# A change to a kernel

A Trainium2 kernel in raw Bass. Each change is traced through the code before it is run; then its result is given, and at the end why.

## The inputs

From the reference program:

~~~python
D_MODEL = 1024
BATCH = 1
SEQ = 1024
DEPTH = 2
N_A_LAYERS = DEPTH // 2
N_B_LAYERS = DEPTH - N_A_LAYERS
POOL_WINDOWS = (2, 4, 8, 16)
N_POOL_GROUPS = len(POOL_WINDOWS)
POOL_GROUP = D_MODEL // N_POOL_GROUPS
HEAD_DIM = 64
N_HEADS = D_MODEL // HEAD_DIM
N_KV_HEADS = 4
GQA_GROUP = N_HEADS // N_KV_HEADS
WINDOW = 128
BLOCK = 128
ROPE_THETA = 10000.0
D_FF = ((8 * D_MODEL + 3 * 256 - 1) // (3 * 256)) * 256
PLE_DIM = 256
RMS_EPS = 1e-6
NEG_INF = -1e30
kernel_name = "yoco_pool_swa_sink_hybrid"
_drawn_inputs = setup_inputs
def setup_inputs(seed: int = 0) -> dict:
    key = jax.random.key(seed)
    ks = jax.random.split(key, 20)
    f32 = jnp.float32
    def nrm(k, shape, fan_in):
        return jax.random.normal(k, shape, f32) * (fan_in ** -0.5)
    def gain(k, shape):
        return 1.0 + 0.05 * jax.random.normal(k, shape, f32)
    return {
        "x": jax.random.normal(ks[0], (BATCH, SEQ, D_MODEL), f32),
        "p": jax.random.normal(ks[1], (DEPTH, BATCH, SEQ, PLE_DIM), f32),
        "mix_pre_g": gain(ks[2], (DEPTH, D_MODEL)),
        "mix_post_g": gain(ks[3], (DEPTH, D_MODEL)),
        "ffn_pre_g": gain(ks[4], (DEPTH, D_MODEL)),
        "ffn_post_g": gain(ks[5], (DEPTH, D_MODEL)),
        "pool_w": nrm(ks[6], (N_A_LAYERS, N_POOL_GROUPS, POOL_GROUP, POOL_GROUP), POOL_GROUP),
        "pool_scale": 1.0 + 0.1 * jax.random.normal(ks[7], (N_A_LAYERS, D_MODEL), f32),
        "kv_norm_g": gain(ks[8], (D_MODEL,)),
        "w_k": nrm(ks[9], (D_MODEL, N_KV_HEADS * HEAD_DIM), D_MODEL),
        "w_v": nrm(ks[10], (D_MODEL, N_KV_HEADS * HEAD_DIM), D_MODEL),
        "w_q": nrm(ks[11], (N_B_LAYERS, D_MODEL, N_HEADS * HEAD_DIM), D_MODEL),
        "w_o": nrm(ks[12], (N_B_LAYERS, N_HEADS * HEAD_DIM, D_MODEL), N_HEADS * HEAD_DIM),
        "sinks": 0.5 * jax.random.normal(ks[13], (N_B_LAYERS, N_HEADS), f32),
        "w_ff_gate": nrm(ks[14], (DEPTH, D_MODEL, D_FF), D_MODEL),
        "w_ff_up": nrm(ks[15], (DEPTH, D_MODEL, D_FF), D_MODEL),
        "w_ff_down": nrm(ks[16], (DEPTH, D_FF, D_MODEL), D_FF),
        "ple_norm_g": gain(ks[17], (DEPTH, D_MODEL)),
        "w_ple_gate": nrm(ks[18], (DEPTH, D_MODEL, D_MODEL), D_MODEL),
        "w_ple_proj": nrm(ks[19], (DEPTH, PLE_DIM, D_MODEL), PLE_DIM),
    }
def setup_inputs(seed=0):
    import zlib
    import numpy as np
    out = dict(_drawn_inputs(seed))
    spreads = {}
    factors = {'sinks': 8.0, 'ple_norm_g': 6.444}
    for name, (base, spread) in spreads.items():
        noise = np.random.default_rng([zlib.crc32(name.encode()), seed]).standard_normal(out[name].shape)
        drawn = base * np.exp(spread * noise) if base else spread * noise
        out[name] = __import__('jax').numpy.asarray(drawn.astype(out[name].dtype))
    for name, factor in factors.items():
        out[name] = (out[name] * factor).astype(out[name].dtype)
    return out
~~~

## The kernel

This version passes the check below. Parts that the changes do not touch are left out, as marked.

~~~python
from contextlib import ExitStack
import numpy as np
import concourse.bass as bass
from concourse import mybir
P = 128
F32 = mybir.dt.float32
F32R = mybir.dt.float32r
BF16 = mybir.dt.bfloat16
ALU = mybir.AluOpType
ACT = mybir.ActivationFunctionType
AX = mybir.AxisListType
D = 1024
# ... lines 13 to 15 left out
KD = D // P
HALF = 512
# ... lines 18 to 35 left out
    first, inner, before = [], [], []
# ... lines 37 to 61 left out
def trunk(nc, I, out):
    ctx = ExitStack()
    with ctx:
# ... lines 65 to 84 left out
            def free(self, e, i):
                return free(self.base[e] + i)
        def sb(name, shape, dt=F32):
            return ctx.enter_context(nc.sbuf_tensor(name, shape, dt))
        def region(name, elements, *uses):
            views = {}
            for use in uses:
                with ExitStack() as inner:
                    for n, shape, dt in use:
                        views[n] = inner.enter_context(nc.sbuf_tensor(n, shape, dt))
            sb(name, [P, elements])
            return views
        ident = sb("ident", [P, P])
        small = sb("small", [P, 64])
        sinks = sb("sinks_row", [P, HEADS])
        def weights(name, shape):
            return [(name + "_hi", shape, F32R), (name + "_lo", shape, F32R)]
        H_VIEWS = region("H_or_query_weights", TILES * D, [("H", [P, TILES * D], F32)],
                         weights("w_q0", [P, KD, GROUP]) + weights("w_q1", [P, KD, GROUP]))
        H = H_VIEWS["H"]
        KIB = 256
        placed_at = []
        def at(kib, *tensors):
            placed_at.append(kib)
# ... lines 109 to 115 stand in the diff
                      ("tmp", [P, D], F32)),
                   at(0, ("b11_hi", PIECES, F32R), ("b11_lo", PIECES, F32R), ("t3_lo", PIECES, F32R)),
                   at(16, ("t3_raw", PIECES, F32)),
                   at(24, ("a11_hi", FORM, F32R), ("a11_lo", FORM, F32R), ("a12_hi", FORM, F32R), ("a12_lo", FORM, F32R),
                      ("m7", [P, HALF], F32), ("d_s4_hi", [P, 2 * P], F32R), ("d_s4_lo", [P, 2 * P], F32R),
                      ("t1_hi", PIECES, F32R), ("t2_hi", PIECES, F32R), ("t3_hi", PIECES, F32R), ("t4_hi", PIECES, F32R),
                      ("wd_hi", [P, 7, HALF], F32R), ("wd_lo", [P, 7, HALF], F32R), ("d_ab_hi", [P, 4, 2 * P], F32R),
                      ("b21_hi", PIECES, F32R), ("b21_lo", PIECES, F32R), ("b22_hi", PIECES, F32R), ("b22_lo", PIECES, F32R),
                      ("t1_lo", PIECES, F32R), ("t4_lo", PIECES, F32R), ("t2_lo", PIECES, F32R),
                      ("s2_hi", FORM, F32R), ("s2_lo", FORM, F32R), ("a22_hi", FORM, F32R), ("a22_lo", FORM, F32R),
                      ("s1_hi", FORM, F32R), ("s1_lo", FORM, F32R), ("s3_hi", FORM, F32R), ("s3_lo", FORM, F32R),
                      ("d_ab_lo", [P, 4, 2 * P], F32R), ("d_ac_hi", [P, 2, 2 * P], F32R), ("d_ac_lo", [P, 2, 2 * P], F32R),
                      ("s4_hi", FORM, F32R), ("s4_lo", FORM, F32R), ("a21_raw", FORM, F32)),
                   at(184, *[(n, [P, HEADS], F32) for n in ("sums", "sink_exp", "sinks_placed", "recip", "sums_placed")]),
                   at(26, ("a11_raw", FORM, F32)), at(30, ("a12_raw", FORM, F32)), at(35, ("d_s4_raw", [P, 2 * P], F32)),
                   at(82, ("wd_raw", [P, 7, HALF], F32)), at(158, ("s2_raw", FORM, F32)), at(162, ("a22_raw", FORM, F32)),
                   at(166, ("s1_raw", FORM, F32)), at(170, ("s3_raw", FORM, F32)), at(172, ("d_ab_raw", [P, 4, 2 * P], F32)),
                   at(178, ("d_ac_raw", [P, 2, 2 * P], F32)), at(182, ("s4_raw", FORM, F32)),
                   at(62, ("e_s4_hi", [P, 2 * P], F32R), ("e_s4_lo", [P, 2 * P], F32R), ("e_ac_hi", [P, 2, 2 * P], F32R),
                      ("e_ac_lo", [P, 2, 2 * P], F32R)),
                   at(63, ("e_s4_raw", [P, 2 * P], F32)), at(66, ("e_ac_raw", [P, 2, 2 * P], F32)),
                   at(24, ("up0_last", [P, HALF], F32)),
                   at(156, ("e_ab_hi", [P, 4, 2 * P], F32R), ("e_ab_lo", [P, 4, 2 * P], F32R)),
                   at(160, ("e_ab_raw", [P, 4, 2 * P], F32)),
                   at(24, ("o_first_hi", [P, KD, P], F32R), ("o_first_lo", [P, KD, P], F32R)),
                   at(132, ("t1_raw", PIECES, F32), ("t4_raw", PIECES, F32), ("t2_raw", PIECES, F32)),
                   at(160, ("o_junk", [P, D], F32)),
                   at(96, ("late_junk", [P, D], F32)), at(28, ("ffn_junk", [P, D], F32)),
                   at(36, *weights("w_pool", [P, KD, GROUP]), ("band_first", [P, 4, P], F32), ("band_inner", [P, 4, P], F32),
                      ("band_before", [P, 4, LONGEST], F32), ("scale_row", [P, D], F32), ("pool_gain", [P, D], F32),
                      ("squares", [P, 2, D], F32), ("pool_xn0", [P, D], F32), ("pool_xn1", [P, D], F32),
                      ("pool_raw0", [P, D], F32), ("pool_raw1", [P, D], F32)),
                   at(92, ("pool_junk", [P, 2, D], F32)),
                   at(164, *weights("xt0", [P, KD, P]), *weights("xt1", [P, KD, P])),
                   at(36, ("w_ple_gate_hi", [P, KD, D], F32R), *weights("w_ple_proj", [P, 2, D]),
                      *weights("pT0", [P, 2, P]), *weights("pT1", [P, 2, P]),
                      ("p_raw0", [P, 2, P], F32), ("p_raw1", [P, 2, P], F32)),
                   at(100, ("w_ple_gate_lo", [P, KD, D], F32R)),
                   at(132, *[(f"back{j}", [P, D], F32) for j in range(TILES)]),
                   at(132, *weights("w_kv", [P, KD, 2 * GROUP])),
                   at(100, ("kT", [P, TILES + 1, KV_HEADS, P], F32), ("V", [P, TILES + 1, GROUP], F32),
                      ("mask", [P, 2, 2 * P], F32),
                      ("cos", [P, TILES, 32], F32), ("sin", [P, TILES, 32], F32)),
                   at(36, *weights("x_turned", [P, TILES, KD, P])), at(36, *weights("w_o", [P, KD, D])),
                   at(132, ("qo", [P, TILES, D], F32)),
                   at(164, *[(f"probs{g}", [P, D], F32) for g in range(KV_HEADS)]),
                   at(180, ("post_gain", [P, D], F32)), at(92, ("ple_sig", [P, 2, HALF], F32)),
                   at(180, ("k_rot", [P, KV_HEADS, 2, HEAD], F32), ("rope_a", [P, 256], F32), ("rope_b", [P, 256], F32)),
                   at(180, ("pt1", [P, KD, P], F32)), at(180, ("q_raw", [P, 2, HALF], F32)),
                   at(24, ("turned_cos", [P, SEQ], F32), ("turned_sin", [P, SEQ], F32)))
        A = B = DD = E = Z
        raw = [Z[f"raw{i}"] for i in range(SLOTS)]
        pool_raw, pool_xn = [Z["pool_raw0"], Z["pool_raw1"]], [Z["pool_xn0"], Z["pool_xn1"]]
        xn, tmp = [Z["xn0"], Z["xn1"]], Z["tmp"]
        xt_hi, xt_lo = [DD["xt0_hi"], DD["xt1_hi"]], [DD["xt0_lo"], DD["xt1_lo"]]
        post_gain = E["post_gain"]
        kT, V = B["kT"], B["V"]
        qo = B["qo"]
        ssum, mean, rstd = [[small[:, 2 * n + p:2 * n + p + 1] for p in range(2)] for n in range(3)]
        ssum2, mean2, rstd2 = [[small[:, 6 + 2 * n + p:7 + 2 * n + p] for p in range(2)] for n in range(3)]
        minus_half, eps = small[:, 12:13], small[:, 13:14]
        neg_row_max = [small[:, 16 + 4 * p:20 + 4 * p] for p in range(2)]
        neg_sinks = small[:, 44:60]
        neg_max = [small[:, 24 + 4 * p:28 + 4 * p] for p in range(2)]
        sink_gap = [small[:, 32 + 4 * p:36 + 4 * p] for p in range(2)]
        sums = Z["sums"]
        sink_exp = Z["sink_exp"]
        sinks_placed = Z["sinks_placed"]
        recip = Z["recip"]
        placed = Z["sums_placed"]
        ps = ctx.enter_context(nc.psum_tensor("ps", [P, 8, HALF], F32))
        def banks(b, n=2):
            return ps[:, b:b + n, :].rearrange("p b c -> p (b c)")
        spill = nc.dram_tensor("residual_spill", (2, P, TILES * D), F32, kind="Internal").ap()
        units = []
# ... lines 191 to 194 left out
        BASE, n = {}, 0
        for name, count in (("ple0", 10), ("kv", 4), ("mask", 1), ("q", 8), ("o", 8), ("ple1", 10)):
            BASE[name] = n
# ... lines 198 to 202 left out
        w_ready = sem("weights_ready")
# ... lines 204 to 210 left out
        def load_unit(sp, base, j, src, g=0):
            if not isinstance(g, int) or base + j + 6 * g >= SLOTS:
                sp.wait_ge(w_ready, base + j + 6 * g - SLOTS + 1)
            slot = raw[(base + j) % SLOTS]
            sp.dma_start(shape_of(src, slot), src).then_inc(loaded(base, j)[0], 16)
        def cut_hi(act, base, j, dst, g=0, columns=slice(0, D)):
            s, value = loaded(base, j, g)
            act.wait_ge(s, value)
            act.activation(dst, shape_of(dst, raw[(base + j) % SLOTS][:, columns]), ACT.Copy).then_inc(hi_done, 1)
        def cut_lo(dve, base, j, dst_hi, dst_lo, g=0):
            dve.wait_ge(hi_done, base + j + 6 * g + 1)
            dve.tensor_tensor(dst_lo, shape_of(dst_lo, raw[(base + j) % SLOTS]), dst_hi.bitcast(F32),
                              ALU.subtract).then_inc(w_ready, 1)
        def cut_hi_scaled(act, base, j, dst, columns):
# ... lines 225 to 227 left out
            for n, scale in enumerate(columns):
                last = act.activation(dst[:, n, :], raw[(base + j) % SLOTS][:, n * width:(n + 1) * width], ACT.Copy,
                                      scale=scale)
            last.then_inc(hi_done, 1)
        def cut_lo_scaled(dve, base, j, dst_hi, dst_lo, columns):
# ... lines 233 to 238 left out
            last.then_inc(w_ready, 1)
# ... lines 240 to 255 left out
        S = {}
# ... lines 257 to 282 left out
        def normed(dve, s, i, p, row=gain, xn=xn):
# ... lines 284 to 297 left out
        def turned_hi(act, s, i, p, dst):
# ... lines 299 to 301 left out
            act.activation(dst, banks(0).rearrange("p (k c) -> p k c", k=KD), ACT.Copy).then_inc(s["hi"][p], 1)
# ... lines 303 to 310 left out
        def staggered(eng, parts, before=(), after=(), head=True, tail=True, unrolled=False):
# ... lines 312 to 376 left out
        def fn_normed(dve, L, i, p):
# ... lines 378 to 380 left out
            dve.scalar_tensor_tensor(out=tmp[:, :], in0=H[:, tile(i, p)], scalar=rstd_f, in1=gain[:, :],
                                     op0=ALU.mult, op1=ALU.mult).then_inc(FN["xn"], 1)
        def fn_turn(pe, L, i, p):
# ... lines 384 to 389 left out
            for k in range(KD):
                last = pe.transpose(banks(6)[:, k * P:(k + 1) * P], tmp[:, k * P:(k + 1) * P], ident[:, :])
# ... lines 392 to 397 left out
        def fn_raw(act, L, i, p):
            n = 2 * i + p
            act.wait_ge(FN["turned"], done(TILES * L + n))
            if n < 4:
                act.activation(piece(t_raw[1], n), ps[:, 6, :], ACT.Copy)
                act.activation(piece(t_raw[4], n), ps[:, 7, :], ACT.Copy).then_inc(FN["raw"], 1)
            else:
                act.activation(piece(t_raw[3], n - 4), ps[:, 6, :], ACT.Copy)
                act.activation(piece(xb["b22"][0], n - 4), ps[:, 7, :], ACT.Copy).then_inc(FN["hi"], 1)
        def fn_hi(act, L, i, p):
            n = 2 * i + p
            if n < 4:
                act.wait_ge(FN["raw"], 1 + 4 * L + n + 1)
                act.activation(piece(xb["b11"][0], n), piece(t_raw[1], n), ACT.Copy)
                act.activation(piece(xb["b21"][0], n), piece(t_raw[4], n), ACT.Copy).then_inc(FN["hi"], 1)
# ... lines 413 to 454 left out
        gain_columns = {name: [gain[:, 8 * n + k:8 * n + k + 1] for k in range(KD)] for n, name in enumerate(("kv", "q"))}
        def column_load(eng, name, src):
            n = ("kv", "q").index(name)
            eng.dma_start(gain[:, 8 * n:8 * n + 8], src.rearrange("(k p) -> p k", p=P), allow_slow_non_contiguous=True).then_inc(gain_loaded, 16)
        GAIN = {"ffn0": 1, "ple0": 2, "kv": 3, "q": 4, "ffn1": 5, "ple1": 6}
        POSTG = {"pool": 1, "ffn0": 2, "o": 3, "ffn1": 4}
# ... lines 461 to 487 left out
        def pool_normed(act, i, p):
# ... lines 489 to 494 left out
            act.activation(pool_xn[p][:, :], H[:, tile(i, p)], ACT.Copy, scale=rstd[p]).then_inc(s["xn"][p], 1)
# ... lines 496 to 499 left out
        m7, up0_last, act_late = Z["m7"], Z["up0_last"], ACT_LATE
# ... lines 501 to 577 left out
        def ffn_load(sp, name, source, L, g, t):
            w = I["w_ff_gate" if source[1] == "1" else "w_ff_up"][L].rearrange("(k p) n -> p k n", p=P)
# ... lines 580 to 585 left out
        def ffn_load_down(sp, L, g):
            sp.wait_ge(F["down"], PRODUCTS * (half_of(L, g, 0) + 1))
            for t in range(2):
                sp.dma_start(wd_raw[:, 2 * t:2 * t + 2, :].rearrange("p c n -> p (c n)"),
                             I["w_ff_down"][L][bass.ds((2 * g + t) * P, P), :]).then_inc(F["wd_loaded"][t], 16)
# ... lines 591 to 703 left out
        def d_copy_first(act, L, g, h, j):
# ... lines 705 to 708 left out
            act.activation(ps[:, (5, 7)[j], :], ps[:, (4, 3)[j], :], ACT.Copy).then_inc(F["d_copied"], 1)
        def d_copy_u(act, L, g, h, j):
# ... lines 711 to 713 left out
            act.activation(ps[:, (6, 3)[j], :], ps[:, (5, 7)[j], :], ACT.Copy).then_inc(F["d_copied"], 1)
        def quarters(x):
            return x.rearrange("p (q c) -> p q c", q=2)
        def d_his(act, L, g, h, batches=range(4)):
# ... lines 718 to 720 left out
            for b in batches:
                act.wait_ge(made[0], made[1] + (2, 2, 3, 4)[b])
                if b == 0:
                    act.activation(ac[0][:, :, :], ac[1][:, :, :], ACT.Copy).then_inc(F["d_hi"], 1)
                if b == 1:
                    a1 = ab[1][:, 0:2, :] if h == 0 else act_late[:, :, 0:QUARTER]
                    act.activation(ab[0][:, 0:2, :], a1, ACT.Copy).then_inc(F["d_hi"], 1)
                if b == 2 and h == 0:
                    act.activation(ab[0][:, 2:4, :], ab[1][:, 2:4, :], ACT.Copy).then_inc(F["d_hi"], 1)
                if b == 2 and h == 1:
                    act.activation(ab[0][:, 2, :], ab[1][:, 2, :], ACT.Copy)
                    act.activation(ab[0][:, 3, :], act_late[:, 1, QUARTER:], ACT.Copy).then_inc(F["d_hi"], 1)
                if b == 3:
                    act.activation(s4[0][:, :], s4[1][:, :], ACT.Copy).then_inc(F["d_hi"], 1)
        def form_hi(act, name, L, g, t):
# ... lines 736 to 739 left out
            act.activation(W[name][0][:, :, :], form_raw(name), ACT.Copy).then_inc(F["form_hi"], 1)
        def form_raw(name):
            return W_RAW["A21" if name == "S2" else name][:, :, :]
        def wd_his(act, L, g, batches):
            r = GROUPS * L + g
            for b in batches:
                act.wait_ge(F["wd_sum"], 4 * r + (2, 2, 3, 4)[b])
                slots = slice(2 * b, min(2 * b + 2, 7))
                act.activation(wd_hi[:, slots, :], wd_raw[:, slots, :], ACT.Copy).then_inc(F["wd_hi"], 1)
# ... lines 749 to 757 left out
        def copy_first(act, L, g, t):
            act.wait_ge(F["product"], nth("A11", L, g, t))
            act.wait_ge(F["silu"], 1 + 2 * tau(L, g, t))
            act.activation(ps[:, 1, :], ps[:, 0, :], ACT.Copy).then_inc(F["copied"], 1)
        def copy_m7(act, L, g, t):
            act.wait_ge(F["product"], nth("S3", L, g, t))
            act.wait_ge(F["act"], 1 + 2 * tau(L, g, t))
            act.activation(m7[:, :], ps[:, 3, :], ACT.Copy).then_inc(F["copied"], 1)
        def copy_u(act, L, g, t):
            act.wait_ge(F["product"], nth("S2", L, g, t))
            act.wait_ge(F["up0"], 1 + tau(L, g, t))
            act.activation(ps[:, 2, :], ps[:, 1, :], ACT.Copy).then_inc(F["copied"], 1)
# ... lines 770 to 772 left out
        def ffn_act_first(act, L):
# ... lines 774 to 779 left out
            def t_hi(m, pieces):
                n = pieces.stop + 3
                act.wait_ge(t_step, steps_of(L, n) + {3: 1, 1: 2, 2: 3, 4: 4}[m])
                act.activation(xb[f"t{m}"][0][:, pieces, :, :], t_raw[m][:, pieces, :, :], ACT.Copy
# ... lines 784 to 894 left out
        def up_second_half(dve, L, g, t):
# ... lines 896 to 901 left out
            dve.tensor_tensor(act_late[:, t, :], ps[:, 1, :], m7[:, :], ALU.add).then_inc(F["up1"], 1)
# ... lines 903 to 907 left out
        def times_up(dve, L, g, t, h):
# ... lines 909 to 914 left out
            else:
                a = act_late[:, t, :]
                dve.tensor_tensor(a, m7[:, :], a, ALU.mult).then_inc(F["act"], 1)
        def d_sums(eng, L, g, h, forms=range(4)):
# ... lines 919 to 923 left out
            else:
                a11, a12, a21, a22 = [act_late[:, t, q * QUARTER:(q + 1) * QUARTER] for q in range(2) for t in range(2)]
# ... lines 926 to 940 left out
        def d_los(eng, L, g, h):
# ... lines 942 to 949 left out
            a1 = ab[2][:, 0:2, :] if h == 0 else act_late[:, :, 0:QUARTER]
# ... lines 951 to 955 left out
            else:
                eng.tensor_tensor(ab[1][:, 2, :], ab[2][:, 2, :], ab[0][:, 2, :].bitcast(F32), ALU.subtract)
                eng.tensor_tensor(ab[1][:, 3, :], act_late[:, 1, QUARTER:], ab[0][:, 3, :].bitcast(F32), ALU.subtract
# ... lines 959 to 961 left out
        def d_adds(dve, L, g, h, first_group=False, between=None):
            u, bank_of, begun = half_of(L, g, h), {x[:2]: x[2] for x in DOWN}, set()
            for k, (name, j, q, c) in enumerate(ADDS):
                dve.wait_ge(F["down"], nth_down(name, j, u))
                n = 4 * h + 2 * q + j
                dst, src = H[:, n * D + c * HALF:n * D + (c + 1) * HALF], ps[:, bank_of[name, j], :]
# ... lines 968 to 1095 left out
        ple_sig = E["ple_sig"]
# ... lines 1097 to 1102 left out
        def ple_pe(pe, L, i, p):
# ... lines 1104 to 1106 left out
            def gate(c, k):
                return product(pe, ps[:, 2 + 2 * p + c, :], [x[p][:, k, :] for x in (xt_hi, xt_lo)],
                               [x[:, k, c * HALF:(c + 1) * HALF] for x in w_pg], k == 0, k == KD - 1)
            if first_tile:
                for k in range(KD):
                    pe.wait_ge(w_ready, BASE[f"ple{L}"] + k + 1)
# ... lines 1113 to 1128 left out
            pe.wait_ge(w_ready, BASE[f"ple{L}"] + 10)
            for c in range(2):
                pe.wait_ge(g["prod"][c], free(t))
                for k in range(2):
                    last = product(pe, ps[:, 6 + c, :], [x[:, k, :] for x in pT[p]],
                                   [x[:, k, c * HALF:(c + 1) * HALF] for x in w_pp], k == 0, k == 1)
# ... lines 1135 to 1141 left out
        def ple_dve(dve, L, i, p):
            g, s, t = G, S[f"ple{L}"], TILES * L + 2 * i + p
            dve.wait_ge(ple_added[L], 1 + 2 * (2 * i + p))
            for c in range(2):
# ... lines 1146 to 1150 left out
                dve.tensor_tensor(tmp[:, c * HALF:(c + 1) * HALF], ps[:, 6 + c, :], ple_sig[:, c, :],
                                  ALU.mult).then_inc(g["prod"][c], 1)
            for c in range(2):
                dve.wait_ge(g["prod"][c], done(t))
                dst = H[:, bass.ds((2 * i + p) * D + c * HALF, HALF)]
                dve.tensor_tensor(dst, dst, tmp[:, c * HALF:(c + 1) * HALF], ALU.add).then_inc(ple_added[L], 1)
        def p_load(sp, L, i, p):
            s = S[f"ple{L}"]
            sp.wait_ge(s["p_lo"][p], s.free("p_lo", i))
            sp.dma_start(p_raw[p][:, :, :], I["pT"][L].rearrange("(k c) t -> c k t", c=P)[:, :, bass.ds((2 * i + p) * P, P)]
                         ).then_inc(p_loaded[p], 16)
        def p_hi(act, L, i, p):
# ... lines 1163 to 1165 left out
            act.activation(pT[p][0][:, :, :], p_raw[p][:, :, :], ACT.Copy).then_inc(s["p_hi"][p], 1)
# ... lines 1167 to 1172 left out
        k_rot, rope_a, rope_b = E["k_rot"], E["rope_a"], E["rope_b"]
# ... lines 1174 to 1203 left out
        def kv_act(act, i, p):
            act.wait_ge(s_kv["k_turned"][p], s_kv.done("k_turned", i))
            act.activation(kT[:, bass.ds(2 * i + p + 1, 1), :, :].rearrange("p a b c -> p (a b c)"),
                           ps[:, 6 + p, :], ACT.Copy).then_inc(k_copied[p], 1)
# ... lines 1208 to 1235 left out
        q_raw, turned_cos, turned_sin = Z["q_raw"], Z["turned_cos"], Z["turned_sin"]
# ... lines 1237 to 1241 left out
        def q_other(n):
            return tmp[:, (n % 2) * HALF:(n % 2 + 1) * HALF] if n < 12 else H[:, (n % 2) * HALF:(n % 2 + 1) * HALF]
        def q_pe(pe, n):
            b, h = Q_STEPS[n]
            g = b // 2
            if n % 4 == 0:
                pe.wait_ge(w_ready, BASE["q"] + 2 * g + 2)
# ... lines 1249 to 1259 left out
        def q_copy(act, n):
# ... lines 1261 to 1265 left out
            act.activation(q_raw[:, n % 2, :], q_bank(n), ACT.Copy).then_inc(q_copied, 1)
        def q_swap(sp, n):
# ... lines 1268 to 1270 left out
            for c in range(4):
                sp.dma_start(q_other(n)[32 * c:32 * c + 32, :], q_raw[32 * (c ^ 1):32 * (c ^ 1) + 32, n % 2, :]
                             ).then_inc(q_swapped[n % 2], 16)
        def q_times_cos(dve, n):
            h = Q_STEPS[n][1]
            dve.wait_ge(q_copied, done(n))
            if n == 0:
                dve.wait_ge(q_tables, 16 + 32)
            dve.tensor_tensor(q_bank(n), q_bank(n), turned_cos[:, h * HALF:(h + 1) * HALF], ALU.mult).then_inc(rope_step, 1)
        def q_rotated(dve, n):
            b, h = Q_STEPS[n]
            dve.wait_ge(q_swapped[n % 2], 16 + 64 * (n // 2 + 1))
            dve.tensor_tensor(q_other(n), q_other(n), turned_sin[:, h * HALF:(h + 1) * HALF], ALU.mult).then_inc(rope_step, 1)
            dve.wait_ge(rope_step, 5 * TILES + 2 * n + 2)
            dve.tensor_tensor(qo[:, 4 * h:4 * h + 4, b * P:(b + 1) * P], q_bank(n).rearrange("p (t c) -> p t c", c=P),
                              q_other(n).rearrange("p (t c) -> p t c", c=P), ALU.add).then_inc(q_rot, 1)
        def q_cut_place(j):
            g, k = j // 2, 4 * (j % 2)
            return [w[:, k:k + 4, :] for w in w_q[g % 2]]
        def q_columns(j):
            return gain_columns["q"][4 * (j % 2):4 * (j % 2) + 4]
        def q_cut_hi(act, j):
            if j < 4 and j % 2 == 0:
                act.wait_ge(h_spilled[0], 16 + 64)
                act.wait_ge(h_spilled[1], 16 + 64 * (j // 2))
                act.wait_ge(s_kv["xn"][1], s_kv.done("xn", j + 1))
            if j in (4, 6):
                act.wait_ge(q_product, done(2 * j - 5))
            cut_hi_scaled(act, BASE["q"], j, q_cut_place(j)[0], q_columns(j))
        def q_cut_lo(dve, j):
# ... lines 1301 to 1307 stand in the diff
        at_probs, at_sum, at_recip, at_normed = [sem(f"att_{x}") for x in ("probs", "sum", "recip", "normed")]
        at_turned, at_pv, at_out = [sem(f"att_{x}") for x in ("p_turned", "pv", "out")]
        at_pt_even, at_pt_odd = [sem(f"att_pt_{x}") for x in ("even", "odd")]
        def scores(pe, n):
            t, g, par = n // 4, n % 4, n % 2
            pe.wait_ge(q_rot, done(4 * g + 1 + 2 * (t // PAIRS)))
            if n >= 2:
                pe.wait_ge(at_probs, n - 1)
            for m in range(GQA):
                half = slice(HEAD * (m % 2), HEAD * (m % 2 + 1))
                k = GQA // 2 * g + m // 2
                last = pe.matmul(ps[:, 2 * par + m % 2, (m // 2) * 256:(m // 2 + 1) * 256].rearrange("p (b c) -> p b c", b=2),
                                 qo[half, t, k * P:(k + 1) * P], kT[half, t:t + 2, g, :], start=True, stop=True)
            last.then_inc(at_scores, 1)
        def softmax_max(dve, n):
            t, g, par = n // 4, n % 4, n % 2
            gs = slice(GQA * g, GQA * (g + 1))
            dve.wait_ge(at_scores, n + 1)
            for m in range(GQA):
                head = banks(2 * par)[:, m * 256:(m + 1) * 256]
                last = dve.tensor_tensor_reduce(head, head, mask[:, min(t, 1), :], -HEAD ** -0.5,
                                                neg_sinks[:, GQA * g + m:GQA * g + m + 1], ALU.add, ALU.min,
                                                neg_max[par][:, m:m + 1])
            last.then_inc(at_neg_max, 1)
# ... lines 1332 to 1342 left out
                last = act.activation(probs[g][:, sl], banks(2 * par)[:, sl], ACT.Exp, scale=-1.0,
                                      bias=neg_max[par][:, m:m + 1], accum_out=sums[:, GQA * g + m:GQA * g + m + 1])
            last.then_inc(at_probs, 1)
        def softmax_recip(dve, n):
            gs = slice(GQA * (n % 4), GQA * (n % 4 + 1))
            dve.wait_ge(at_probs, n + 1)
            dve.tensor_tensor(placed[:, gs], sums[:, gs], sink_exp[:, gs], ALU.add).then_inc(at_sum, 1)
            dve.wait_ge(at_sum, n + 1)
            dve.reciprocal(recip[:, gs], placed[:, gs]).then_inc(at_recip, 1)
        def softmax_norm(pool, n):
            g = n % 4
            gs = slice(GQA * g, GQA * (g + 1))
            by_head = probs[g][:, :].rearrange("p (h k) -> p h k", h=GQA)
            pool.wait_ge(at_recip, n + 1)
            pool.tensor_tensor(by_head, by_head, recip[:, gs].unsqueeze(2).to_broadcast([P, GQA, 2 * P]), ALU.mult
                               ).then_inc(at_normed, 1)
        def turn_probs(pe, n):
            pe.wait_ge(at_normed, n + 1)
            if n == 0:
                pe.wait_ge(q_rot, done(LAST_Q - 2))
            for k in range(8):
                if n >= 1 and k % 4 == 0:
                    pe.wait_ge((at_pt_even, at_pt_odd)[k // 4], n)
                last = pe.transpose(banks(4)[:, k * P:(k + 1) * P], probs[n % 4][:, k * P:(k + 1) * P], ident[:, :])
# ... lines 1367 to 1382 stand in the diff
            pe.wait_ge(at_pt_odd, n + 1)
            if n == 0:
# ... lines 1385 to 1391 stand in the diff
                                        ].rearrange("p (m c) -> p m c", m=2),
                                     V[:, t + b, g * HEAD:(g + 1) * HEAD], by_block[:, 2 * r:2 * r + 2, b, :],
                                     start=(b == 0), stop=(b == 1))
            last.then_inc(at_pv, 1)
        def att_out(act, n):
            t, g = n // 4, n % 4
            act.wait_ge(at_pv, n + 1)
            act.activation(qo[:, t, g * 256:(g + 1) * 256], ps[:, 6 + g % 2, (g // 2) * 256:(g // 2 + 1) * 256], ACT.Copy
                           ).then_inc(at_out, 1)
        w_o = (A["w_o_hi"], A["w_o_lo"])
        s_o = S["o"]
        EARLY = 2
        def o_hi(act, i, p):
            if isinstance(i, int) and i == 0:
                act.wait_ge(at_turned, STEPS_A)
            act.wait_ge(at_out, 8 * i + 4 * p + 4)
            act.wait_ge(s_o["used"][p], s_o.free("used", i))
            act.activation(xt_hi[p][:, :, :].rearrange("p k c -> p (k c)"),
                           qo[:, bass.ds(2 * i + p, 1), :].rearrange("p a b -> p (a b)"), ACT.Copy).then_inc(s_o["hi"][p], 1)
        def o_lo(dve, i, p):
            dve.wait_ge(s_o["hi"][p], s_o.done("hi", i))
            dve.tensor_tensor(xt_lo[p][:, :, :].rearrange("p k c -> p (k c)"),
                              qo[:, bass.ds(2 * i + p, 1), :].rearrange("p a b -> p (a b)"),
                              xt_hi[p][:, :, :].rearrange("p k c -> p (k c)").bitcast(F32), ALU.subtract
# ... lines 1416 to 1425 left out
        def o_product(pe, x, p, c, k):
            return product(pe, ps[:, 2 + 2 * p + c, :], [y[:, k, :] for y in x],
                           [y[:, k, c * HALF:(c + 1) * HALF] for y in w_o], k == 0, k == KD - 1)
        def o_pe_first(pe, blocks):
            for k in blocks:
                if k == 0:
                    pe.wait_ge(s_o["lo"][0], s_o.done("lo", 0))
                    pe.wait_ge(at_probs, STEPS_A)
                pe.wait_ge(w_ready, BASE["o"] + k + 1)
# ... lines 1435 to 1451 left out
        def _(sp):
            x_t = I["x"].rearrange("b (t p) d -> p (b t) d", p=P)
# ... lines 1454 to 1456 left out
            sp.dma_start(B["band_first"][:, :, :], I["band_first"]).then_inc(first_consts_loaded, 16)
            w = I["pool_w"][0].rearrange("g c n -> (g c) n")
            x_load(1)
            for name in ("band_inner", "band_before"):
                sp.dma_start(B[name][:, :, :], I[name]).then_inc(pool_consts_loaded, 16)
            sp.dma_start(ident[:, :], I["identity"]).then_inc(pool_consts_loaded, 16)
            row_load(sp, B["scale_row"], I["pool_scale"][0], pool_raw_loaded[0])
# ... lines 1464 to 1468 left out
            sp.dma_start(sinks[:, :], I["sinks"][0].partition_broadcast(P)).then_inc(consts_loaded, 16)
# ... lines 1470 to 1504 left out
            def ple_loads(L):
                base, last = BASE[f"ple{L}"], (GROUPS - 1, 1)
                def load_back(j):
                    sp.dma_start(Z[f"back{j}"][:, :], spill[L][:, j * D:(j + 1) * D]).then_inc(F["back"][j], 16)
                for k in range(SLOTS):
                    sp.wait_ge(F["product"], nth("A11" if (base + k) % SLOTS < 4 else "S3", L, *last))
                    load_unit(sp, base, k, rows(I["w_ple_gate"][L], k))
# ... lines 1512 to 1516 left out
                for k in range(SLOTS, KD):
                    load_unit(sp, base, k, rows(I["w_ple_gate"][L], k))
# ... lines 1519 to 1521 left out
                for k in range(2):
                    load_unit(sp, base, KD + k, rows(I["w_ple_proj"][L], k))
# ... lines 1524 to 1530 left out
            for j in range(4):
                load_unit(sp, BASE["kv"], j, quarter(I["w_k"] if j < 2 else I["w_v"], j % 2))
            load_unit(sp, BASE["mask"], 0, I["mask_unit"])
# ... lines 1534 to 1538 left out
            def q_load(j):
                g, k = j // 2, 4 * (j % 2)
                load_unit(sp, BASE["q"], j, I["w_q"][0].rearrange("(k p) n -> p k n", p=P)[:, k:k + 4, g * GROUP:(g + 1) * GROUP])
            def o_load(k):
                load_unit(sp, BASE["o"], k, rows(I["w_o"][0], k))
# ... lines 1544 to 1555 left out
            for name, dst in (("rope_cos", B["cos"][:, :, :]), ("rope_sin", B["sin"][:, :, :])):
                sp.dma_start(dst, I[name]).then_inc(consts_loaded, 16)
# ... lines 1558 to 1570 left out
            for name, dst in (("turned_cos", turned_cos), ("turned_sin", turned_sin)):
                sp.dma_start(dst[:, :], I[name]).then_inc(q_tables, 16)
# ... lines 1573 to 1592 left out
        def _(pool):
# ... lines 1594 to 1633 left out
            for n in range(STEPS_A):
                softmax_norm(pool, n)
                if n == STEPS_A // 2:
                    o_first_hi(pool)
                if n == STEPS_A // 2 + 2:
# ... lines 1639 to 1643 left out
        def _(act):
            def gain_row(name, src):
                row_load(act, gain, src, gain_loaded)
            act.dma_start(B["pool_gain"][:, 0:KD], I["mix_pre_g"][0].rearrange("(k p) -> p k", p=P),
# ... lines 1648 to 1651 left out
            def pool_cut(i, p):
                for j in range(2):
                    act.wait_ge(w_pool_scaled, j + 1)
                    dst = w_pool[0][:, 4 * j:4 * j + 4, :]
                    act.activation(dst, shape_of(dst, pool_raw[j]), ACT.Copy).then_inc(pool_w_hi, 1)
                row_load(act, post_gain, I["mix_post_g"][0], post_gain_loaded)
                gain_row("ffn0", I["ffn_pre_g"][0])
# ... lines 1659 to 1666 left out
            def ffn(L):
# ... lines 1668 to 1676 left out
                def gate_cut(k):
                    cut_hi(act, BASE[f"ple{L}"], k, w_pg[0][:, k, :])
# ... lines 1679 to 1683 left out
                row_load(act, post_gain, I["ffn_post_g"][L], post_gain_loaded)
# ... lines 1685 to 1695 left out
                gain_row(f"ple{L}", I["ple_norm_g"][L])
# ... lines 1697 to 1712 left out
                for k in range(2):
                    cut_hi(act, BASE[f"ple{L}"], KD + k, w_pp[0][:, k, :])
                p_hi(act, L, 0, 0)
            def ple(L):
# ... lines 1717 to 1720 left out
                def cuts(i, p):
                    if L == 0 and isinstance(i, int) and i == PAIRS - 1:
                        for j in (2 * p, 2 * p + 1):
                            if j == 0:
                                act.wait_ge(gain_loaded, 16 * GAIN["q"])
                            cut_hi_scaled(act, BASE["kv"], j, kv_dst(j)[0], kv_columns(j))
# ... lines 1727 to 1731 left out
            def both_gains(i, p):
                for par in range(2):
                    act.wait_ge(S["ple0"]["xn"][par], S["ple0"].done("xn", PAIRS - 1))
                column_load(act, "kv", I["kv_norm_g"])
                column_load(act, "q", I["mix_pre_g"][1])
            def ready(act, i, p):
                act.wait_ge(ple_added[0], 3 + 2 * (2 * i + p))
            def kv_cuts(i, p):
                n = 2 * i + p
                if n == 0:
                    cut_hi(act, BASE["mask"], 0, mask[:, 0, :], columns=slice(0, 2 * P))
                if n in (4, 5):
                    q_cut_hi(act, n - 4)
                if n == TILES - 1:
                    for j in (2, 3):
                        q_cut_hi(act, j)
            kv_parts = [(1, lambda i, p: kv_hi(act, i, p)), (2, at_first(both_gains)),
                        (2, lambda i, p: square_sum(act, s_kv, i, p, ready)),
                        (0, kv_cuts), (-1, lambda i, p: kv_act(act, i, p))]
            ffn(0)
            ple(0)
            staggered(act, kv_parts, head=False, unrolled=True)
            def o_cut_hi(k):
                cut_hi(act, BASE["o"], k, w_o[0][:, k, :])
            for n in range(len(Q_STEPS)):
                q_copy(act, n)
                if n in (4, 5, 8, 9):
                    q_cut_hi(act, 4 + (n - 4) // 4 * 2 + n % 2)
                if n == 10:
                    softmax_exp(act, 0)
                if n == 12:
# ... lines 1763 to 1783 stand in the diff
                    o_cut_hi(k)
# ... lines 1785 to 1790 stand in the diff
                            (0, lambda i, p: output_squares(act, s_o, i, p)), (-2, lambda i, p: fn_hi(act, 1, i, p)),
                            (0, first_forms(1))],
                      tail=False, unrolled=True)
            ffn(1)
            ple(1)
        @block.vector
        def _(dve):
            def first_forms(L):
                return at_tile(TILES - 3, lambda i, p: [form_lo(dve, n, L, 0, 0) for n in ("A11", "A12")])
            def fn_parts(L):
                return lambda i, p: fn_lo(dve, L, i, p) if 2 * i + p >= 4 else None
            def fn_late_parts(L):
                return lambda i, p: fn_fourth_form(dve, L, 2 * i + p) if 2 * i + p >= 4 else fn_lo(dve, L, i, p)
            s = s_pool
            def pool_cut(i, p):
                dve.wait_ge(pool_gain_loaded, 16)
                for j in range(2):
                    dve.wait_ge(pool_raw_loaded[j], (32, 16)[j])
                    for k in range(4):
                        w = pool_raw[j][:, k * GROUP:(k + 1) * GROUP]
                        g = 2 * j + k // 2
                        last = dve.scalar_tensor_tensor(out=w, in0=w, scalar=B["pool_gain"][:, 4 * j + k:4 * j + k + 1],
                                                        in1=B["scale_row"][:, g * GROUP:(g + 1) * GROUP],
# ... lines 1814 to 1828 left out
            def ffn(L):
# ... lines 1830 to 1844 left out
                def gate_cut(k):
                    cut_lo(dve, BASE[f"ple{L}"], k, *[w[:, k, :] for w in w_pg])
# ... lines 1847 to 1867 left out
                for k in range(2):
                    cut_lo(dve, BASE[f"ple{L}"], KD + k, *[w[:, k, :] for w in w_pp])
                p_lo(dve, L, 0, 0)
            def ple(L):
                s = S[f"ple{L}"]
                def cuts(i, p):
                    if L == 0 and isinstance(i, int) and i == PAIRS - 1:
                        for j in (2 * p, 2 * p + 1):
                            if j == 0:
                                dve.wait_ge(gain_loaded, 16 * GAIN["q"])
                            cut_lo_scaled(dve, BASE["kv"], j, *kv_dst(j), kv_columns(j))
# ... lines 1879 to 1886 left out
            def kv_cuts(i, p):
                n = 2 * i + p
                if n == 0:
                    dve.wait_ge(hi_done, BASE["mask"] + 1)
                    dve.tensor_copy(mask[:, 1, :], raw[BASE["mask"] % SLOTS][:, 2 * P:4 * P]).then_inc(w_ready, 1)
# ... lines 1892 to 1899 left out
            def first_maximum():
# ... lines 1901 to 1906 left out
                dve.wait_ge(hi_done, BASE["mask"] + 1)
# ... lines 1908 to 1927 left out
            def o_cut_lo(k):
                cut_lo(dve, BASE["o"], k, *[w[:, k, :] for w in w_o])
# ... lines 1930 to 1932 left out
            for n in range(STEPS_A):
                if 1 <= n < STEPS_A - 1:
                    softmax_recip(dve, n + 1)
                if n + 3 < STEPS_A:
                    softmax_max(dve, n + 3)
                probs_copy_even(dve, n)
                if n + 3 >= STEPS_A:
                    o_cut_lo(n + 3 - STEPS_A)
            def rows_ready(i, p):
                dve.wait_ge(h_back, 16 + 16 * TILES)
                dve.wait_ge(post_gain_loaded, 16 * POSTG["o"])
                dve.wait_ge(gain_loaded, 16 * GAIN["ffn1"])
# ... lines 1945 to 1951 left out
        def _(pe):
# ... lines 1953 to 1982 left out
                return lambda i, p: turn(pe, s, i, p)
            ffn(0)
            ple_parts = [[(0, lambda i, p, L=L: ple_pe(pe, L, i, p))] for L in range(2)]
            kv_parts = [(1, turned(s_kv)), (0, lambda i, p: kv_pe(pe, i, p)), (-1, lambda i, p: kv_turn(pe, i, p))]
            staggered(pe, ple_parts[0], after=kv_parts, head=False, unrolled=True)
            pe.wait_ge(w_ready, BASE["kv"] + 4)
            staggered(pe, kv_parts, head=False, tail=False, unrolled=True)
            for n in range(len(Q_STEPS)):
                if n == 9:
                    pe.wait_ge(s_kv["lo"][1], s_kv.done("lo", PAIRS - 1))
                    scores(pe, 0)
                if n == 11:
                    scores(pe, 1)
                if n == 14:
                    scores(pe, 2)
                q_pe(pe, n)
                if n == 0:
                    kv_turn(pe, PAIRS - 1, 1)
            pe.wait_ge(v_copied, TILES)
            scores(pe, 3)
            for n in range(STEPS_A):
                if n == STEPS_A - 1:
                    o_pe_first(pe, range(EARLY))
# ... lines 2006 to 2013 stand in the diff
            staggered(pe, ple_parts[1], head=False, unrolled=True)
_INS = ["x", "mix_pre_g", "mix_post_g", "ffn_pre_g", "ffn_post_g", "pool_w", "pool_scale", "kv_norm_g", "w_k", "w_v",
        "w_q", "w_o", "sinks", "w_ff_gate", "w_ff_up", "w_ff_down", "ple_norm_g", "w_ple_gate", "w_ple_proj"]
def kernel(**inputs):
    import numpy as _np
    import concourse.bacc as _bacc
    from concourse import mybir as _mybir
    from concourse.bass_utils import run_bass_kernel_spmd as _run
    nc = _bacc.Bacc("TRN2", target_bir_lowering=False, num_devices=1, dynamic_dma_scratch_size=1024)
    arrays = {name: _np.ascontiguousarray(inputs[name]) for name in _INS}
    p = inputs["p"]
    arrays["pT"] = _np.ascontiguousarray(_np.asarray(p).reshape(p.shape[0], SEQ, PLE).transpose(0, 2, 1))
    arrays.update(constants())
    I = {}
    for name, a in arrays.items():
        I[name] = nc.dram_tensor(f"in_{name}", a.shape, _mybir.dt.from_np(a.dtype), kind="ExternalInput").ap()
    out = nc.dram_tensor("out_0", (1, SEQ, D), F32, kind="ExternalOutput").ap()
    trunk(nc, I, out)
    r = _run(nc, [{f"in_{k}": v for k, v in arrays.items()}], core_ids=[0])
    return r.results[0]["out_0"]
~~~

## The check

Each version is built for the chip and then run in the instruction-level simulator with its race detector on. The run must end, and the outputs must be finite and agree with the reference within bounds. A version can fail by a data race, a semaphore race, a deadlock, NaN or inf, wrong values, a read of memory that it has not written, or a refusal by the build. The simulator fills memory that was never written with NaN and refuses most reads of bytes that still belong to an earlier tile.

## Change 1, to the kernel above

~~~diff
--- before.py
+++ after.py
@@ -109,7 +109,8 @@
             return ([(f"below_{len(placed_at)}", [P, kib * KIB], F32)] if kib else []) + list(tensors)
         PIECES = [P, 4, 4, P]
         FORM = [P, 4, P]
-        GAIN_VIEWS = region("gain_or_late_activations", D, [("gain", [P, D], F32)], [("act_late", [P, 2, HALF], F32)])
+        GAIN_VIEWS = region("gain_or_late_activations", D, [("gain", [P, D], F32)], [("act_late", [P, 2, HALF], F32)],
+                            [("pt2", [P, KD, P], F32)])
         gain, ACT_LATE = GAIN_VIEWS["gain"], GAIN_VIEWS["act_late"]
         Z = region("Z", 186 * KIB,
                    at(0, *[(f"raw{i}", [P, D], F32) for i in range(SLOTS)], ("xn0", [P, D], F32), ("xn1", [P, D], F32),
@@ -1301,7 +1302,7 @@
             cut_lo_scaled(dve, BASE["q"], j, *q_cut_place(j), q_columns(j))
         STEPS_A = TILES * KV_HEADS
         probs = [DD[f"probs{g}"] for g in range(KV_HEADS)]
-        pt = [tmp[:, :].rearrange("p (k c) -> p k c", k=KD), E["pt1"]]
+        pt = [tmp[:, :].rearrange("p (k c) -> p k c", k=KD), E["pt1"], GAIN_VIEWS["pt2"]]
         mask = B["mask"]
         neg_sinks_set = sem("neg_sinks_set")
         at_scores, at_neg_max, at_gap = [sem(f"att_{x}") for x in ("scores", "neg_max", "sink_gap")]
@@ -1367,16 +1368,16 @@
             last.then_inc(at_turned, 1)
         def probs_copy_even(dve, n):
             dve.wait_ge(at_turned, n + 1)
-            if n >= 2:
-                dve.wait_ge(at_pv, n - 1)
-            dve.tensor_copy(pt[n % 2][:, 0:4, :].rearrange("p a b -> p (a b)"), ps[:, 4, :]).then_inc(at_pt_even, 1)
+            if n >= 3:
+                dve.wait_ge(at_pv, n - 2)
+            dve.tensor_copy(pt[n % 3][:, 0:4, :].rearrange("p a b -> p (a b)"), ps[:, 4, :]).then_inc(at_pt_even, 1)
         def probs_copy_odd(act, n):
             act.wait_ge(at_turned, n + 1)
             if n < 2:
                 act.wait_ge(q_rot, done(LAST_Q))
-            else:
-                act.wait_ge(at_pv, n - 1)
-            act.activation(pt[n % 2][:, 4:8, :].rearrange("p a b -> p (a b)"), ps[:, 5, :], ACT.Copy).then_inc(at_pt_odd, 1)
+            if n >= 3:
+                act.wait_ge(at_pv, n - 2)
+            act.activation(pt[n % 3][:, 4:8, :].rearrange("p a b -> p (a b)"), ps[:, 5, :], ACT.Copy).then_inc(at_pt_odd, 1)
         def values(pe, n):
             t, g = n // 4, n % 4
             pe.wait_ge(at_pt_even, n + 1)
@@ -1385,7 +1386,7 @@
                 pe.wait_ge(q_rot, done(LAST_Q))
             if n >= 2:
                 pe.wait_ge(at_out, n - 1)
-            by_block = pt[n % 2].rearrange("p (m b) c -> p m b c", b=2)
+            by_block = pt[n % 3].rearrange("p (m b) c -> p m b c", b=2)
             for b in range(2):
                 for r in range(2):
                     last = pe.matmul(ps[HEAD * r:HEAD * (r + 1), 6 + g % 2, (g // 2) * 256:(g // 2 + 1) * 256
@@ -1763,21 +1764,20 @@
                     softmax_exp(act, 1)
                 if n == 14:
                     softmax_exp(act, 2)
-            act.wait_ge(w_ready, BASE["q"] + KD)
-            gain_row("ffn1", I["ffn_pre_g"][1])
             for n in range(STEPS_A):
                 if 0 < n < STEPS_A - 2:
                     softmax_exp(act, n + 2)
                 if n == STEPS_A - 1:
                     o_cut_hi(EARLY)
-                if n >= 2:
-                    att_out(act, n - 2)
+                if n % 2 == 0:
+                    for earlier in range(max(n - 3, 0), n - 1):
+                        att_out(act, earlier)
                 probs_copy_odd(act, n)
                 if n == 0:
                     act.wait_ge(q_product, done(LAST_Q))
                     for k in range(EARLY):
                         o_cut_hi(k)
-            for n in range(STEPS_A - 2, STEPS_A):
+            for n in range(STEPS_A - 3, STEPS_A):
                 att_out(act, n)
             def o_cuts(i, p):
                 for k in range(EARLY + 1, KD):
@@ -1785,6 +1785,7 @@
             def o_gain(i, p):
                 act.wait_ge(at_pv, STEPS_A)
                 row_load(act, post_gain, I["mix_post_g"][1], post_gain_loaded)
+                gain_row("ffn1", I["ffn_pre_g"][1])
             staggered(act, [(0, at_first(o_gain)), (0, at_first(o_cuts)), (1, not_first(lambda i, p: o_hi(act, i, p))),
                             (-2, lambda i, p: fn_raw(act, 1, i, p)), (-1, lambda i, p: fn_squares(act, 1, i, p)),
                             (0, at_last(lambda i, p: first_hi(act, 1))),
@@ -2006,8 +2007,9 @@
                 turn_probs(pe, n)
                 if n + 4 < STEPS_A:
                     scores(pe, n + 4)
-                if n >= 1:
-                    values(pe, n - 1)
+                if n % 2 == 1:
+                    for earlier in range(max(n - 2, 0), n):
+                        values(pe, earlier)
             values(pe, STEPS_A - 1)
             staggered(pe, [(0, lambda i, p: o_pe(pe, i, p))], head=False, tail=False, unrolled=True)
             ffn(1)
~~~

### Trace

1. The hunks, in order.
- `GAIN_VIEWS` gets a third view, `pt2` `[P, KD, P]`, over the bytes of `gain` and `act_late`.
- `pt` becomes three buffers: `tmp`, `pt1`, `pt2`.
- `probs_copy_even/odd` use `pt[n % 3]` and wait for `at_pv >= n - 2` from n = 3; the odd copy keeps its `q_rot` wait for n < 2.
- `values` reads `pt[n % 3]`.
- The ACT loop drops `wait_ge(w_ready, BASE["q"] + KD)` and the early `gain_row("ffn1")`. `att_out` runs in pairs at even n, with a tail of three.
- `o_gain` now issues `gain_row("ffn1")`.
- The PE loop runs `values` in pairs at odd n.

2. Shape of `pt2`. KD·P = 8·128 = 1024 fp32 elements, exactly the D elements of the region, so SBUF does not grow. `pt1` has the same shape and is also a handle from `region`, so slicing and `.rearrange` act on the same kind of object. VectorE and ScalarE write it and TensorE reads it from SBUF, which is legal for each.

3. Coverage of `values`, with STEPS_A = 8·4 = 32. n = 1 gives range(0,1) = 0; n = 3 gives 1, 2; n = 5 gives 3, 4; n = 17 gives 15, 16; n = 31 gives 29, 30; the trailing call gives 31. Each step occurs once and in ascending order, so `at_pv >= k` means that values(k−1) has finished.

4. Coverage of `att_out`. n = 0 gives range(0,−1), empty; n = 2 gives range(0,1) = 0; n = 4 gives 1, 2; n = 16 gives 13, 14; n = 30 gives 27, 28; the tail gives 29, 30, 31. That is 32 increments of `at_out`, in order.

5. Does the rotation protect `pt`? copy(n) overwrites what values(n−3) reads. `wait_ge(at_pv, n - 2)` is met once values(n−3) has incremented. At n = 3, `at_pv >= 1` covers values(0) on `tmp`; at n = 5, `at_pv >= 3` covers values(2) on `pt2`; at n = 31, `at_pv >= 29` covers values(28) on `pt1`. Both copying engines have the wait, and `values` waits for `at_pt_even` and `at_pt_odd` at n + 1. The reuse distance and the wait agree.

6. Who last used the bytes of `pt2` before copy(2)?
- `gain_columns` occupy columns 0 to 15. DVE writes 0:512 and ACT writes 512:1024.
- ACT reads the columns in `cut_hi_scaled`, and DVE's low cut follows the high cut through `hi_done`. `q_pe` waits for `w_ready, BASE["q"] + 2 * g + 2`, at g = 3 all eight cuts. turn_probs(2) comes later on PE, and DVE waits for `at_turned >= 3`. That chain covers ACT's and DVE's reads for the DVE write.
- The columns' DMA writes had landed by the `gain_loaded, 16 * GAIN["q"]` waits.
- For ACT's half, the last readers are the ple0 row reads. `both_gains` makes ACT wait for both parities of `S["ple0"]["xn"]` through PAIRS − 1.

So the removed `w_ready` wait is replaced by the `at_turned` chain.

7. What else did the removed wait guard? It stood before the loop and protected the DMA that overwrote `gain`. That DMA has moved. `o_cut_hi(0)` and `(1)` write over `x_turned` at 36 KiB and keep `wait_ge(q_product, done(LAST_Q))`. `cut_hi` still waits for its load. Nothing printed loses an order.

8. First use of `tmp` and `pt1`. Steps 0 and 1 still select them. ACT waits for `q_rot` at `done(LAST_Q)`, which covers `q_raw` and the rope scratch under `pt1`. Copy(2) on ACT follows both waits in its own stream. turn_probs(0) waits for `q_rot` at `done(LAST_Q - 2)`, unchanged, before DVE's copy into `tmp`. Step 1's DVE copy into `pt1` follows DVE's own rotations, whose swaps were awaited by `q_swapped`.

9. The moved `gain_row("ffn1")`. ACT first executes `act.wait_ge(at_pv, STEPS_A)`, so every `values` has read `pt2`, the last being n = 29. Those values had waited for both copies, so writes are covered too. Issue order alone would not order the DMA with anything, but this wait does. It is still the fifth increment of `gain_loaded`; the earlier four had landed. `rows_ready` on DVE waits for 16·5 = 80, together with `post_gain_loaded` for the row issued just before it in the same function. Could DVE stop ACT from reaching it? `at_pv = 32` needs only copy_even(31), the last statement family in the DVE loop before `rows_ready`. The inside of `row_load` is left out, but its call form is the same.

10. PSUM banks 6 and 7. values(n) and att_out(n) use bank 6 + n%2. values(n) waits for `at_out >= n - 1`, so att_out(n−2), the previous user of that bank, has finished; values(n) beside att_out(n−1) touches the other bank. The Trainium skill's PSUM page treats any two engines in one bank and quadrant as a collision, and the parity plus the wait excludes that here also when values run in pairs. The output halves of a bank are evacuated before the next step's `start=True`, and within a step the two values of `r` write different quadrants, so clearing bits harms no open sum.

11. Deadlock, PE side. At odd n, values(n−2) and values(n−1) need att_out(n−4) and att_out(n−3), which ACT runs at even n−1 before copy_odd(n−1). Those need values(n−3), issued by PE at n−2. At n = 5: att_out(1), (2) at ACT 4 need `at_pv` 2 and 3 from PE 3. At n = 31: `at_out >= 29` needs att_out(28), run at ACT 30, which needs values(28) from PE 29. The trailing values(31) needs `at_out >= 30`, att_out(29) in the tail, which needs values(29) from PE 31. No cycle.

12. Deadlock through the copies. turn_probs(n) needs copy(n−1), which needs values(n−4). PE has then issued up to n−3 for odd n and n−2 for even n. scores(n+4) needs exp(n+2), which ACT runs at the start of its trip n, before `att_out`. att_out(n−2) at even n needs values(n−2) from PE trip n−1, whose scores(n+3) needs exp(n+1) from ACT trip n−1. This closes.

13. Last trips. At PE 31 `o_pe_first` needs low cuts 0 and 1, which DVE makes at 29 and 30 after copies needing `at_pv` 27 and 28; PE 29 supplies values(27) and (28). It also needs `at_probs` 32, from ACT trip 29. `o_first_hi` in Pool at n = 16 is unprinted; tile 0 needs four outputs, and att_out(3) runs at ACT 6, so a wait for that tile is met.

14. Do the reads of `qo` stay ordered? att_out(n) overwrites columns g·256 of tile t, the same columns scores(n) read. `at_pv >= n + 1` follows turn_probs(n), normalization and scores(n). Delaying the write only widens that gap. `o_hi` waits for `at_out >= 8i + 4p + 4`, and order is preserved.

15. Does `softmax_exp(n+2)` lean on the old `at_pv` waits? Its reused `probs` and `sums` belong to step n−2, whose turn is covered by ACT's own earlier `at_turned` waits; `at_turned` implies normalization and the reciprocal. The weaker wait does not touch this.

16. Weighing. No fault was found in rotation, bank use, semaphore counts or progress. The riskiest new access is copy(2) into the `gain` bytes, closed at its start by the `w_ready` to `at_turned` chain and `both_gains`, and at its end by `act.wait_ge(at_pv, STEPS_A)`. What remains is an unseen mid-loop waiter in the omitted lines. The forecast is a pass.

Verdict before the run: it passes the check (chance of passing: 88 in 100).

### Result

The version passed the check.

## Why change 1 passed

A near version failed with a data race:

~~~text
RaceCondition: Single-core race (core 0)
WRITE(o_first_hi) without proper synchronization with prior op WRITE(pt2) which is Activation instruction #837, but this WRITE is only synchronized with Activation instructions through #834.
Prior Instruction I-2803 : ACT Activation wait:S[att_pv]>=12 out=[dt.float32@pt2_set+512:[[1024, 128], [1, 512]]] in=[dt.float32@ps_set+2560:[[4096, 128], [1, 512]], 0, 1, 0] func=ActivationFunctionType.Copy  update:S[att_pt_odd]++1
Current Instruction I-1301 :  PL TensorCopy wait:S[att_out]>=4 out=[dt.float32r@o_first_hi_set:[[1024, 128], [1, 1024]]] in=[dt.float32@qo_set:[[8192, 128], [1, 1024]]]  update:S[hi0]++1
~~~

From that version to this one:

~~~diff
--- before.py
+++ after.py
@@ -110,5 +110,6 @@
         PIECES = [P, 4, 4, P]
         FORM = [P, 4, P]
-        GAIN_VIEWS = region("gain_or_late_activations", D, [("gain", [P, D], F32)], [("act_late", [P, 2, HALF], F32)])
+        GAIN_VIEWS = region("gain_or_late_activations", D, [("gain", [P, D], F32)], [("act_late", [P, 2, HALF], F32)],
+                            [("pt2", [P, KD, P], F32)])
         gain, ACT_LATE = GAIN_VIEWS["gain"], GAIN_VIEWS["act_late"]
         Z = region("Z", 186 * KIB,
@@ -162,5 +163,5 @@
                    at(180, ("post_gain", [P, D], F32)), at(92, ("ple_sig", [P, 2, HALF], F32)),
                    at(180, ("k_rot", [P, KV_HEADS, 2, HEAD], F32), ("rope_a", [P, 256], F32), ("rope_b", [P, 256], F32)),
-                   at(180, ("pt1", [P, KD, P], F32)), at(24, ("pt2", [P, KD, P], F32)), at(180, ("q_raw", [P, 2, HALF], F32)),
+                   at(180, ("pt1", [P, KD, P], F32)), at(180, ("q_raw", [P, 2, HALF], F32)),
                    at(24, ("turned_cos", [P, SEQ], F32), ("turned_sin", [P, SEQ], F32)))
         A = B = DD = E = Z
@@ -1302,5 +1303,5 @@
         STEPS_A = TILES * KV_HEADS
         probs = [DD[f"probs{g}"] for g in range(KV_HEADS)]
-        pt = [tmp[:, :].rearrange("p (k c) -> p k c", k=KD), E["pt1"], E["pt2"]]
+        pt = [tmp[:, :].rearrange("p (k c) -> p k c", k=KD), E["pt1"], GAIN_VIEWS["pt2"]]
         mask = B["mask"]
         neg_sinks_set = sem("neg_sinks_set")
@@ -1764,6 +1765,4 @@
                 if n == 14:
                     softmax_exp(act, 2)
-            act.wait_ge(w_ready, BASE["q"] + KD)
-            gain_row("ffn1", I["ffn_pre_g"][1])
             for n in range(STEPS_A):
                 if 0 < n < STEPS_A - 2:
@@ -1787,4 +1786,5 @@
                 act.wait_ge(at_pv, STEPS_A)
                 row_load(act, post_gain, I["mix_post_g"][1], post_gain_loaded)
+                gain_row("ffn1", I["ffn_pre_g"][1])
             staggered(act, [(0, at_first(o_gain)), (0, at_first(o_cuts)), (1, not_first(lambda i, p: o_hi(act, i, p))),
                             (-2, lambda i, p: fn_raw(act, 1, i, p)), (-1, lambda i, p: fn_squares(act, 1, i, p)),
~~~

The third probabilities buffer needs 4 KiB that nothing else touches during the 32 attention steps. The near version put it at `at(24, ("pt2", ...))`, the offset where `o_first_hi` also starts. Pool writes `o_first_hi` in mid-loop (`if n == STEPS_A // 2: o_first_hi(pool)`), with `att_out >= 4` as that instruction's own wait; `softmax_norm(pool, 16)`, just before it in Pool's loop, has waited for `at_recip`, but neither wait covers the ACT copy at n = 14. The message pairs that write with the ACT copy waiting for `att_pv >= 12`. Since the wait is `n - 2`, this is n = 14, and 14 % 3 = 2 selects `pt2`. Pool was ordered with ACT only through #834, not #837.

The passing version takes `pt2` from `GAIN_VIEWS`. There the only rival in the loop would be the `gain_row("ffn1", ...)` DMA, which formerly started before it. It now stands in `o_gain` after `act.wait_ge(at_pv, STEPS_A)`, so all `values` reads, and the copies they waited for, are over. At the start, `q_pe` waits for all eight query cuts before `turn_probs(2)`, and `both_gains` had ACT wait for the ple0 row's use. Leaving the row load early with the new placement was not run.

The deciding rule comes from the message and the code's layout: when two engines access the same bytes, through whichever views, and at least one of them writes, the later access must be ordered after the earlier one, here by a wait.

On a chip. No chip run of this version is shown, and a pass in the simulator leaves that open.

The trace in hindsight. The forecast was right. Steps 6 and 9 decided it: they close the beginning and end of `pt2`'s life in the `gain` bytes. Step 9 has one false phrase: "copy_even(31), the last statement family in the DVE loop". The last statement is `o_cut_lo(n + 3 - STEPS_A)`, at n = 31 `o_cut_lo(2)`, whose high cut ACT issues earlier in its own trip 31, so progress holds. The other counts recompute correctly. Step 9 leaned on the left-out `row_load`, and step 13 on the left-out `o_first_hi`, whose wait the near version's message shows as `att_out >= 4`. The pass settles, for the simulator, the doubt about an unseen waiter in mid-loop.

To carry over. When a rotating buffer gains a slot laid over an existing region, list every view of those bytes that any engine or DMA uses while the rotation runs, and find the wait at the start and the end of the slot's life.
